# A change to a kernel

A Trainium2 kernel in Tile. Each change is traced through the code before it is run; then its result is given, and at the end why.

## The inputs

From the reference program:

~~~python
D_MODEL = 1024
BATCH = 1
SEQ = 512
DEPTH = 1
N_MEM = 256
NSA_WIDTH = D_MODEL // 2
HG_WIDTH = D_MODEL - NSA_WIDTH
NSA_HEAD_DIM = 64
NSA_HEADS = NSA_WIDTH // NSA_HEAD_DIM
NSA_KV_GROUPS = 2
NSA_HPG = NSA_HEADS // NSA_KV_GROUPS
CMP_BLOCK = 32
CMP_STRIDE = 16
CMP_HIDDEN = 256
SEL_BLOCK = 64
SEL_TOP_N = 16
WINDOW = 512
Q_BLOCK = 128
FORCE_BONUS = 1.0e4
HG_KEY_DIM = 128
HG_VAL_DIM = 128
HG_HEADS = HG_WIDTH // HG_VAL_DIM
HG_CHUNK = 64
XA_HEADS = 4
XA_HEAD_DIM = D_MODEL // XA_HEADS
MOE_GROUPS = 4
MOE_EXPERTS_PER_GROUP = 8
MOE_N_EXPERTS = MOE_GROUPS * MOE_EXPERTS_PER_GROUP
MOE_TOP_K = 2
MOE_D_FF = 512
MOE_BLOCK = 128
DEEPNORM_ALPHA = (2.0 * DEPTH) ** 0.25
DEEPNORM_BETA = (8.0 * DEPTH) ** -0.25
LN_EPS = 1e-5
RMS_EPS = 1e-6
NEG_INF = -1e30
NSA_Q_COLS = NSA_HEADS * NSA_HEAD_DIM
NSA_KV_COLS = NSA_KV_GROUPS * NSA_HEAD_DIM
NSA_GATE_COLS = NSA_HEADS * 3
HG_QF_COLS = HG_HEADS * HG_KEY_DIM
HG_IV_COLS = HG_HEADS * HG_VAL_DIM
~~~

The reference program's inputs, by name, type and shape:

~~~text
x: float32 [1, 512, 1024]
mem: float32 [1, 256, 1024]
w_in: float32 [1, 1024, 3352]
cmp_pe_k: float32 [1, 32, 64]
cmp_pe_v: float32 [1, 32, 64]
cmp_w1_k: float32 [1, 2048, 256]
cmp_w2_k: float32 [1, 256, 64]
cmp_w1_v: float32 [1, 2048, 256]
cmp_w2_v: float32 [1, 256, 64]
nsa_norm_g: float32 [1, 512]
hg_lb_logits: float32 [2, 512]
hg_norm_g: float32 [1, 128]
w_out: float32 [1, 1024, 1024]
ln1_g: float32 [1, 1024]
ln1_b: float32 [1, 1024]
xa_wq: float32 [1, 1024, 1024]
xa_wk: float32 [1, 1024, 1024]
xa_wv: float32 [1, 1024, 1024]
xa_wo: float32 [1, 1024, 1024]
ln2_g: float32 [1, 1024]
ln2_b: float32 [1, 1024]
moe_w_group: float32 [1, 1024, 4]
moe_b_group: float32 [1, 4]
moe_w_expert: float32 [1, 1024, 32]
moe_b_expert: float32 [1, 32]
moe_w_gate: float32 [1, 32, 1024, 512]
moe_w_up: float32 [1, 32, 1024, 512]
moe_w_down: float32 [1, 32, 512, 1024]
ln3_g: float32 [1, 1024]
ln3_b: float32 [1, 1024]
~~~

## The kernel

This version passes the check below. Parts that the changes do not touch are left out, as marked.

~~~python
from contextlib import ExitStack
from itertools import zip_longest
import numpy as np
import concourse.bacc as bacc
import concourse.bass as bass
import concourse.tile as tile
from concourse import mybir
from concourse.bass_utils import run_bass_kernel_spmd
F32 = mybir.dt.float32
F32R = mybir.dt.float32r
BF16 = mybir.dt.bfloat16
I32 = mybir.dt.int32
U8 = mybir.dt.uint8
AF = mybir.ActivationFunctionType
OP = mybir.AluOpType
AX = mybir.AxisListType
P = 128
S = 512
D = 1024
NT = S // P
KD = D // P
NEG = -1e30
ALPHA = 2.0 ** 0.25
LN_EPS = 1e-5
RMS_EPS = 1e-6
NE = 32
FF = 512
MORE = 7
COUNT = "an expert has 512 tokens at most"
FITS = "a block starts below the number of token-expert pairs, 1024"
def body(ctx, tc, A, out):
    nc = tc.nc
    V, SC, PO, PE, SP = nc.vector, nc.scalar, nc.gpsimd, nc.tensor, nc.sync
    const = ctx.enter_context(tc.tile_pool(name="const", bufs=1))
    res = ctx.enter_context(tc.tile_pool(name="res", bufs=1))
    lnp = ctx.enter_context(tc.tile_pool(name="lnp", bufs=4))
    psum = ctx.enter_context(tc.tile_pool(name="psum", bufs=1, space=bass.MemoryType.PSUM))
    cA = ctx.enter_context(ExitStack())
    cna = cA.enter_context(tc.tile_pool(name="cna", bufs=1))
    strm = cA.enter_context(tc.tile_pool(name="strm", bufs=3))
    soft = cA.enter_context(tc.tile_pool(name="soft", bufs=2))
    one = cA.enter_context(tc.tile_pool(name="one", bufs=1))
    cR = ctx.enter_context(ExitStack())
    two = cR.enter_context(tc.tile_pool(name="two", bufs=1, side="right"))
    def slot(tag, name, shape, dt=F32):
        pool = res if tag[0] == "x" else one if tag[0] == "r" else two
        return pool.tile([P] + list(shape), dt, name=name, tag=tag)
    BANKS = {"ps": 4, "pj": 2, "ph": 2}
    turn = [0]
    def bank(name, tag=None):
        if tag is None:
            tag = ("ps", "pj", "ps", "ph", "ps", "pj", "ps", "ph")[turn[0] % 8]
            turn[0] += 1
        return psum.tile([P, 512], F32, name=name, tag=tag, bufs=BANKS[tag])
    def f(ap):
        return ap.bitcast(F32)
    def mm(o, l, r, start, stop):
        PE.matmul(o, l, r, start=start, stop=stop, skip_group_check=True)
    def mm3(o, lh, ll, rh, rl, start, stop):
        mm(o, lh, rh, start, False)
        mm(o, lh, rl, False, False)
        mm(o, ll, rh, False, stop)
    def parts(hi, lo, src, scale=None):
        if scale is None:
            SC.copy(hi, src)
            V.tensor_tensor(lo, src, f(hi), OP.subtract)
        else:
            SC.activation(hi, src, AF.Copy, scale=scale)
            V.scalar_tensor_tensor(lo, src, scale, f(hi), op0=OP.mult, op1=OP.subtract)
# ... lines 70 to 73 left out
    jmp = soft.tile([P, P], F32, name="jmp", tag="Pt")
    PO.iota(jmp, pattern=[[1, P]], base=0, channel_multiplier=-1, allow_small_or_imprecise_dtypes=True)
    ident = const.tile([P, P], F32, name="ident")
    V.tensor_scalar(ident, jmp, 0.0, None, op0=OP.is_equal)
    identb = cna.tile([P, P], BF16, name="identb")
    V.tensor_scalar(identb, jmp, 0.0, None, op0=OP.is_equal)
    maskb = cna.tile([P, P], BF16, name="maskb")
    V.tensor_scalar(maskb, jmp, 0.0, NEG, op0=OP.is_gt, op1=OP.mult)
    before = const.tile([P, P], BF16, name="before")
    V.tensor_scalar(before, jmp, 0.0, None, op0=OP.is_gt)
    lm = cna.tile([P, 8, P], U8, name="lm")
    xor = soft.tile([P, 2, P], I32, name="xor", tag="PT", bufs=3)
# ... lines 86 to 88 left out
    xf = soft.tile([P, 2, P], F32, name="xf", tag="PT", bufs=3)
# ... lines 90 to 96 left out
    onesb = const.tile([P, P], BF16, name="onesb")
    PO.memset(onesb, 1.0)
    ones = cna.tile([P, P], F32, name="ones")
    PO.memset(ones, 1.0)
    epsr = const.tile([P, 2], F32, name="epsr")
    PO.memset(epsr[:, 0:1], RMS_EPS)
    PO.memset(epsr[:, 1:2], LN_EPS)
    sm = soft.tile([48, P], F32, name="sm", tag="Pt")
# ... lines 105 to 111 left out
    def stream(todo, look=2, place={}):
        halves = [(n, a) for n in range(len(todo)) for a in range(2)]
        raws = {}
        for n in range(len(halves) + look):
            if n < len(halves):
                t, a = halves[n]
                w = sum(s.shape[1] for s in todo[t])
                raw = strm.tile([P, 4, w], F32, name="raw", tag="raw", bufs=3)
# ... lines 120 to 124 left out
            if n >= look:
# ... lines 126 to 128 left out
                else:
                    hl = strm.tile([P, 2, 4, raw.shape[2]], F32R, name="hl", tag="hl", bufs=3)
# ... lines 131 to 133 left out
    def proj_T(ws, rhs, outs):
        for a in range(2):
            w = next(ws)
            for c, o in enumerate(outs):
                cs = slice(c * P, (c + 1) * P)
                for k in range(4):
                    n = 4 * a + k
                    mm3(o, w[:, 0, k, cs], w[:, 1, k, cs], rhs(0, n), rhs(1, n), n == 0, n == KD - 1)
    def proj_N(ws, lhs, outs, ends=None):
        for a in range(2):
            w = next(ws)
            for i, o in enumerate(outs):
                for k in range(4):
                    n = 4 * a + k
                    mm3(o, lhs(0, n, i), lhs(1, n, i), w[:, 0, k, :], w[:, 1, k, :], n == 0 and i % 2 == 0, n == KD - 1)
                if a == 1 and ends:
                    ends(i)
    def halves_of_banks(name, n, tag=None):
        bs = [bank(name, tag) for _ in range(n // 2)]
        return bs, [bs[i // 2][:, (i % 2) * 256:(i % 2) * 256 + 256] for i in range(n)]
    def cols(c, n):
        return win[:, c:c + n]
    c0 = 1304
    CF, CQ, CI, CG = c0 + 512, c0, c0 + 1024, c0 + 1536
# ... lines 158 to 170 left out
    def x_rhs(r, n):
        return xT[r][n // 4][:, n % 4, :]
    def x_lhs(r, n, i):
        return xT[r][n // 4][:, n % 4, i * P:(i + 1) * P]
    ps = bank("pssm")
    PE.transpose(ps[:, 0:48], sm, ident[:48, :48])
    smT = cna.tile([P, 48], F32, name="smT")
# ... lines 178 to 180 left out
    lbt = cna.tile([P, 4, 4], F32, name="lbt")
# ... lines 182 to 188 left out
    lb = cna.tile([P, 2, 4], F32, name="lb")
    V.tensor_tensor(lb[:, 0, :], lbt[:, 1, :], lbt[:, 3, :], OP.mult)
    V.tensor_scalar(lb[:, 1, :], lb[:, 0, :], -1.0, 1.0, op0=OP.mult, op1=OP.add)
    CT = slot("r3", "CT", [2, 2, S])
# ... lines 193 to 199 left out
    KK = [slot(f"k{s}", f"KK{s}", [2, 2, S], F32R) for s in range(2)]
# ... lines 201 to 208 left out
    w1 = []
# ... lines 210 to 213 left out
    QS = [slot(f"q{a}", f"QS{a}", [4, S], F32R) for a in range(2)]
# ... lines 215 to 221 left out
    VN = slot("r5", "VN", [2, NT * 256])
    CMs = VN[:, 1].rearrange("p (a c) -> p a c", a=2)
    VN = VN[:, 0].rearrange("p (i c) -> p i c", c=256)
    bs, os_ = halves_of_banks("psv", NT)
    proj_N(ws, x_lhs, os_)
    for n in range(2):
        SC.copy(VN[:, 2 * n:2 * n + 2, :], bs[n].rearrange("p (i c) -> p i c", c=256))
    pg = bank("psg")
    proj_T(ws, x_rhs, [pg])
    gT = soft.tile([24, S], F32, name="gT", tag="Pt")
    SC.copy(gT, pg[0:24, :])
    ps = bank("psg2")
    for i in range(NT):
        PE.transpose(ps[:, i * 24:(i + 1) * 24], gT[:, i * P:(i + 1) * P], ident[:24, :24])
    G = cna.tile([P, NT, 24], F32, name="G")
    V.tensor_scalar(G, ps[:, 0:96].rearrange("p (i c) -> p i c", c=24), -80.0, None, op0=OP.max)
    SC.activation(G, G, AF.Exp, scale=-1.0)
    V.tensor_scalar(G, G, 1.0, None, op0=OP.add)
    V.reciprocal(G, G)
# ... lines 241 to 252 left out
    w2 = []
    for s, nm in enumerate(("k", "v")):
        t = spare[:, 1024 + s * 256:1280 + s * 256].rearrange("p (c m) -> p c m", m=P)
        for r in range(2):
            SP.dma_start(t[:, :, r * 64:(r + 1) * 64], A[f"cmp_w2_{nm}"][0].rearrange("(c p) d -> p c d", p=P))
        w2.append(t)
    for jq in range(4):
        for j in range(4):
            for s in range(2):
                mm(psc[s * 64:(s + 1) * 64, 0:256], Bt[s][:, 4 * jq + j, :], w1[jq][:, s, j, :], jq == 0 and j == 0,
                   jq == 3 and j == 3)
    hid = soft.tile([P, 2, 256], F32, name="hid", tag="PT", bufs=3)
    hid, hu = hid[:, 0], hid[:, 1]
    SC.copy(hid, psc[:, 0:256])
    V.tensor_tensor(hu, hid, hid, OP.mult)
    V.tensor_scalar(hu, hu, 0.044715, 1.0, op0=OP.mult, op1=OP.add)
    V.tensor_tensor(hu, hu, hid, OP.mult)
    V.tensor_scalar(hu, hu, -20.0, None, op0=OP.max)
    SC.activation(hu, hu, AF.Exp, scale=-2.0 * float(np.sqrt(2.0 / np.pi)))
    V.tensor_scalar(hu, hu, 1.0, None, op0=OP.add)
    V.reciprocal(hu, hu)
    V.tensor_tensor(hid, hid, hu, OP.mult)
    ps = bank("pshT", "ph")
    for c in range(2):
        PE.transpose(ps[:, c * P:(c + 1) * P], hid[:, c * P:(c + 1) * P], ident)
    hT = spare[:, 256:512].rearrange("p (c t) -> p c t", t=P)
    V.tensor_copy(hT, ps[:, 0:256].rearrange("p (c t) -> p c t", t=P))
# ... lines 280 to 282 left out
    ps = bank("pskc", "ph")
    for c in range(2):
        mm(ps[:, 0:64], w2[0][:, c, :], hT[:, c, 0:64], c == 0, c == 1)
    KC = slot("r2", "KC", [2, 8, P], F32R)
    PO.memset(f(KC), 0.0)
    for hh in range(8):
        g, q = hh // 4, hh % 4
        qs = slice(32 * q, 32 * q + 32)
        parts(KC[:, 0, hh, qs], KC[:, 1, hh, qs], ps[:, 32 * g:32 * g + 32])
    VC = cna.tile([P, 2, 2, P], F32, name="VC")
    PO.memset(VC, 0.0)
    for g in range(2):
        ps = bank("psvc", "ph")
        for c in range(2):
            mm(ps[:, 0:64], hv[:, g, c].rearrange("p a b -> p (a b)"), w2[1][:, c, 0:64], c == 0, c == 1)
        for q in range(4):
            r = slice(32 * q, 32 * q + 32)
            V.tensor_copy(VC[r, g, q // 2, (q % 2) * 64:(q % 2) * 64 + 64], ps[r, 0:64])
    cval, cneg = (spare[:, c:c + P].rearrange("p (i n) -> p i n", n=32) for c in (0, 128))
# ... lines 302 to 305 left out
    CC = slot("r3", "CC", [2, 2, S])
    ScT, PcT = CC[:, 0], CC[:, 1]
    for g in range(2):
        ps = bank("psct", "ph")
        for q in range(4):
            for r in range(2):
                mm(ps, KC[:, r, 4 * g + q, :], QS[g][:, q, :], q == 0 and r == 0, q == 3 and r == 1)
        SC.copy(ScT[:, g, :], ps)
    for i in range(NT):
        ps = bank("psc2", "ph")
        for g in range(2):
            PE.transpose(ps[:, g * P:(g + 1) * P], ScT[:, g, i * P:(i + 1) * P], ident)
        sc_ = spare[:, 1536 + (i % 2) * 256:1792 + (i % 2) * 256].rearrange("p (h n) -> p h n", n=32)
        st = soft.tile([P, 3, 8], F32, name="sct")
# ... lines 320 to 330 left out
        ps = bank("psc3", "ph")
        for g in range(2):
            PE.transpose(ps[:, g * P:(g + 1) * P], sc_[:, 4 * g:4 * g + 4, :].rearrange("p h n -> p (h n)"), ident)
        SC.copy(PcT[:, :, i * P:(i + 1) * P], ps[:, 0:256].rearrange("p (g t) -> p g t", t=P))
    offp = [0, 128, 384, 768]
    offt = {0: 0, 1: 512, 3: 896, 2: 1024}
    ON = slot("x1", "ON", [4, S])
    def nsa_pair(hp):
# ... lines 339 to 341 left out
        for b in range(2):
            for r in range(2):
                h = 2 * hp + r
                Pt = soft.tile([P, 1280], F32, name="Pt")
                st = soft.tile([P, 3, 4], F32, name="st")
# ... lines 347 to 363 left out
                PT = soft.tile([P, 1280], F32, name="PT", bufs=3)
                for js in ((0,), (1, 3), (2,)):
                    ps = bank("pspt", "ps")
                    c = 0
                    for j in js:
                        for i in range(j, NT):
                            PE.transpose(ps[:, c:c + P], Pt[:, offp[i] + j * P:offp[i] + (j + 1) * P], ident)
                            c += P
                    o0 = offt[js[0]]
                    (V.tensor_copy if js[0] == 1 else SC.copy)(PT[:, o0:o0 + c], ps[:, 0:c])
                PTs[r] = PT
                yield
            for j in range(NT):
                for r in range(2):
                    n = (NT - j) * P
                    mm(oT[r * 64:(r + 1) * 64, j * P:S], VN[:, j, b * P + g * 64:b * P + g * 64 + 64],
                       PTs[r][:, offt[j]:offt[j] + n], b == 0 and j == 0, False)
        mm(oT, VC[:, g, hp % 2, :], PcT[:, g, :], False, True)
        SC.copy(ON[:, hp, :], oT)
    Q0 = slot("x0", "Q0", [4, S])
    F_ = slot("r0", "F", [4, S])
    K_ = slot("r1", "K", [4, S])
    def hgrn_f():
        for c in range(2):
            pf = [bank("psf", "pj") for _ in range(2)]
            proj_T(ws, x_rhs, pf)
            hs = slice(2 * c, 2 * c + 2)
            for n in range(2):
                V.tensor_scalar(K_[:, 2 * c + n, :], pf[n], -43.0, None, op0=OP.max)
            SC.activation(K_[:, hs], K_[:, hs], AF.Exp, scale=-1.0)
            SC.activation(K_[:, hs], K_[:, hs], AF.Ln, bias=1.0)
            SC.activation(K_[:, hs], K_[:, hs], AF.Exp, scale=-1.0)
            for n in range(2):
                h = 2 * c + n
# ... lines 398 to 400 left out
    def hgrn_q():
        for c in range(2):
            pf = [bank("psq", "pj") for _ in range(2)]
            proj_T(ws, x_rhs, pf)
            for n in range(2):
                SC.copy(Q0[:, 2 * c + n], pf[n])
    HI = slot("r4", "HI", [NT, 512])
    def hgrn_i():
        for c in range(2):
            bs, os_ = halves_of_banks("psi", NT, "pj")
            proj_N(ws, x_lhs, os_)
            for n in range(2):
                SC.copy(HI[:, 2 * n:2 * n + 2, c * 256:(c + 1) * 256], bs[n].rearrange("p (i c) -> p i c", c=256))
    KL = K_
    OH = Q0
    def hgrn_head(h):
        ATT = soft.tile([P, 1280], F32, name="ATT")
        AD = ATT[:, 0:S].rearrange("p (a t) -> p a t", t=P)
        PO.memset(AD, 0.0)
        def level_out(n, lhs, rhs):
            ps = bank("psl", "ph")
            for a in range(4):
                ts = slice(a * P, (a + 1) * P)
                mm(ps[:, ts], lhs[:, ts], rhs[:, ts], a == 0, a == 3)
            V.copy_predicated(AD, lm[:, n, :].unsqueeze(1).to_broadcast([P, 4, P]),
                              ps.rearrange("p (a t) -> p a t", t=P))
        qu, kl, cm = QU[:, h], KL[:, h], F_[:, h]
        CM = CMs[:, h % 2]
# ... lines 429 to 442 left out
        QK = soft.tile([P, 3, P], F32, name="QK", tag="Pt")
        Qx, Kx = QK[:, 0:2], QK[:, 2]
        SC.copy(Qx[:, 0, :], qu[:, 2 * P:3 * P])
        V.tensor_scalar(Qx[:, 1, :], qu[:, 3 * P:4 * P], cm[:, 2:3], None, op0=OP.mult)
        V.tensor_scalar(Kx, kl[:, 0:P], cm[:, 1:2], None, op0=OP.mult)
        qx = Qx.rearrange("p a t -> p (a t)")
        ps = bank("psx", "ph")
# ... lines 450 to 453 left out
        mm(ps2[:, 0:2 * P], kl[:, P:2 * P], qx, True, True)
        SC.copy(ATT[:, 4 * P:8 * P], ps)
        SC.copy(ATT[:, 8 * P:10 * P], ps2[:, 0:2 * P])
        po = bank("pso", "ph")
        for j in range(NT):
            hi = HI[:, j, h * P:(h + 1) * P]
            mm(po[:, j * P:(j + 1) * P], hi, AD[:, j, :], j == 0, False)
            if j < 3:
                c = (4 * P, 8 * P, 7 * P)[j]
                mm(po[:, (j + 1) * P:S], hi, ATT[:, c:c + (3 - j) * P], False, j == 2)
        SC.copy(OH[:, h, :], po)
    QU = slot("r2", "QU", [4, S])
    def nsa(hp):
        for _ in nsa_pair(hp):
            pass
    def hgrn(*heads):
        for _ in zip_longest(*[hgrn_head(h) for h in heads]):
            pass
# ... lines 472 to 482 left out
    def rms(pr, n):
        rr = soft.tile([P, S], F32, name="rr", tag="PT", bufs=3)
        SC.activation(rr, pr, AF.Ln, scale=1.0 / n, bias=epsr[:, 0:1])
        SC.activation(rr, rr, AF.Exp, scale=-0.5)
        return rr
    pr = bank("psr")
    for c in range(4):
        sq = soft.tile([P, S], F32, name="sq", tag="PT", bufs=3)
# ... lines 491 to 493 left out
    for c in range(4):
        V.scalar_tensor_tensor(ON[:, c, :], ON[:, c, :], nsag[:, c:c + 1], rr, op0=OP.mult, op1=OP.mult)
    SC.copy(mix[0][0], ON)
    V.tensor_tensor(mix[1][0], ON, f(mix[0][0]), OP.subtract)
    HG = slot("r3", "HG", [4, S])
# ... lines 499 to 507 left out
    V.tensor_scalar(sg, HG, -43.0, None, op0=OP.max)
    SC.activation(sg, sg, AF.Exp, scale=-1.0)
    SC.activation(sg, sg, AF.Ln, bias=1.0)
    SC.activation(sg, sg, AF.Exp, scale=-1.0)
    PO.tensor_tensor(sg, sg, HG, OP.mult)
    for h in range(4):
        sq = soft.tile([P, S], F32, name="sq2", tag="PT", bufs=3)
# ... lines 515 to 519 left out
        V.tensor_tensor(OH[:, h], OH[:, h], sg[:, h], OP.mult)
        SC.copy(mix[0][1][:, h], OH[:, h])
        V.tensor_tensor(mix[1][1][:, h], OH[:, h], f(mix[0][1][:, h]), OP.subtract)
    def bcast_rows(t, names):
        for n, nm in enumerate(names):
            SP.dma_start(t[:, n, :], A[nm].to_broadcast([P, D]))
        return t
    stats = {}
    def statistics(xs, i, c, key, n):
        if (key, i) not in stats:
            stats[key, i] = lnp.tile([P, 4, 6], F32, name="bst")[:, 0:n, :]
        V.bn_stats(stats[key, i][:, c, :], xs)
    def residual(xs, ps, i, c, key):
        V.scalar_tensor_tensor(xs, xs, ALPHA, ps, op0=OP.mult, op1=OP.add)
        statistics(xs, i, c, key, 4)
    def layer_norm(xt, gb, i, key, spread=False):
        ag = lnp.tile([P, 2], F32, name="bag")
        rs = lnp.tile([P, 1], F32, name="brs")
        V.bn_aggr(ag, stats[key, i].rearrange("p a b -> p (a b)"))
        if spread:
            V.tensor_scalar(ag[:, 0:1], ag[:, 0:1], -1.0, None, op0=OP.mult)
            SC.activation(xt, xt, AF.Identity, bias=ag[:, 0:1])
            PO.tensor_tensor(xt, xt, gb[:, 0, :], OP.mult)
        else:
            V.scalar_tensor_tensor(xt, xt, ag[:, 0:1], gb[:, 0, :], op0=OP.subtract, op1=OP.mult)
        SC.activation(rs, ag[:, 1:2], AF.Ln, bias=epsr[:, 1:2])
        SC.activation(rs, rs, AF.Exp, scale=-0.5)
        V.scalar_tensor_tensor(xt, xt, rs, gb[:, 1, :], op0=OP.mult, op1=OP.add)
    x1 = [slot(f"x{a}", f"x1{a}", [2, D]) for a in range(2)]
# ... lines 549 to 551 left out
    def wcols(nm):
        return [[A[nm][0][:, c * 256:(c + 1) * 256]] for c in range(4)]
    def tok(x, i):
        return x[i // 2][:, i % 2, :]
    ws = stream(wcols("w_out"))
    for c in range(4):
        bs, os_ = halves_of_banks("psm", NT)
        cs = slice(c * 256, (c + 1) * 256)
        proj_N(ws, lambda r, n, i: mix[r][n // 4][:, n % 4, i * P:(i + 1) * P], os_,
               lambda i: residual(tok(x1, i)[:, cs], os_[i], i, c, 1))
    for _ in ws:
        pass
    for i in range(NT):
        layer_norm(tok(x1, i), gb1, i, 1)
    mn = slot("r0", "mn", [2, D])
    for m in range(2):
        SP.dma_start(mn[:, m, :], A["mem"][0, m * P:(m + 1) * P, :])
    mT = [slot(f"r{3 + r}", f"mT{r}", [KD, 256], F32R) for r in range(2)]
    for m in range(2):
        for a in range(2):
            ps = bank("psmt")
            for k in range(4):
                PE.transpose(ps[:, k * P:(k + 1) * P], mn[:, m, (4 * a + k) * P:(4 * a + k + 1) * P], ident)
            ks, ts = slice(4 * a, 4 * a + 4), slice(m * P, (m + 1) * P)
            parts(mT[0][:, ks, ts], mT[1][:, ks, ts], ps.rearrange("p (k t) -> p k t", t=P))
    XV = [slot(f"r{r}", f"XV{r}", [2, D], F32R) for r in range(2)]
    ws = stream(wcols("xa_wv") + wcols("xa_wk") + wcols("xa_wq"))
    for c in range(4):
        bs, os_ = halves_of_banks("psxv", 2)
        proj_N(ws, lambda r, n, m: mT[r][:, n, m * P:(m + 1) * P], os_)
        cs = slice(c * 256, (c + 1) * 256)
        parts(XV[0][:, :, cs], XV[1][:, :, cs], bs[0].rearrange("p (m c) -> p m c", c=256))
    XK = [slot(f"k{r}", f"XK{r}", [KD, 256], F32R) for r in range(2)]
    for c in range(4):
        ps = [bank("psxk") for _ in range(2)]
# ... lines 587 to 590 left out
    for i in range(NT):
        for a in range(2):
            ps = bank("pst")
            for k in range(4):
                PE.transpose(ps[:, k * P:(k + 1) * P], tok(x1, i)[:, (4 * a + k) * P:(4 * a + k + 1) * P], ident)
            ts = slice(i * P, (i + 1) * P)
            parts(x1T[0][a][:, :, ts], x1T[1][a][:, :, ts], ps.rearrange("p (k t) -> p k t", t=P))
    XO = []
    for h in range(4):
        XQ = slot(f"q{h % 2}", "XQ", [2, 2, S], F32R)
# ... lines 601 to 604 left out
        Px = soft.tile([P, 1280], F32, name="Px", tag="Pt")[:, 0:1024].rearrange("p (i m) -> p i m", m=256)
        st = soft.tile([P, 3, 4], F32, name="st")
        for i in range(NT):
            ps = bank("psxs", "ps")
            for kk in range(2):
                n = 2 * h + kk
                ts = slice(i * P, (i + 1) * P)
                mm3(ps[:, 0:256], XQ[:, 0, kk, ts], XQ[:, 1, kk, ts], XK[0][:, n, :], XK[1][:, n, :], kk == 0, kk == 1)
            V.tensor_reduce(st[:, 0, i:i + 1], ps[:, 0:256], AX.X, OP.max, negate=True)
# ... lines 614 to 616 left out
        PXT = [soft.tile([P, 1280], F32R, name=f"PXT{r}", tag="PT", bufs=3)[:, 0:1024].rearrange("p (m t) -> p m t", t=S)
               for r in range(2)]
        for m in range(2):
            ps = bank("psxp", "ph")
            for i in range(NT):
                PE.transpose(ps[:, i * P:(i + 1) * P], Px[:, i, m * P:(m + 1) * P], ident)
            parts(PXT[0][:, m, :], PXT[1][:, m, :], ps)
        xo = slot(f"r{2 + h}", "XO", [2, 2, S], F32R)
        for kk in range(2):
            n = 2 * h + kk
            ps = bank("psxo", "ph")
            for m in range(2):
                cs = slice(n * P, (n + 1) * P)
                mm3(ps, XV[0][:, m, cs], XV[1][:, m, cs], PXT[0][:, m, :], PXT[1][:, m, :], m == 0, m == 1)
            parts(xo[:, 0, kk, :], xo[:, 1, kk, :], ps)
# ... lines 632 to 634 left out
    cR.close()
    wsrc = [(e, kind, hf) for e in range(NE) for kind in "gud" for hf in range(2)]
    W = {}
    ringA = ctx.enter_context(tc.tile_pool(name="ringA", bufs=1, side="right", reuse_waits="tile"))
    ring = [(ringA, n) for n in range(8)]
    sent = [0]
    def next_place(shape, name):
        pool, place = ring[sent[0] % len(ring)]
        sent[0] += 1
        return pool.tile([P] + shape, F32, name=name, tag=f"w{place}")
    def pump(n=6):
        for e, kind, hf in wsrc[sent[0]:sent[0] + n]:
            t = next_place([2, D] if kind == "d" else [4, FF], f"w{kind}")
            if kind == "d":
                src = A["moe_w_down"][0, e, hf * 256:(hf + 1) * 256, :]
            else:
                src = A["moe_w_gate" if kind == "g" else "moe_w_up"][0, e, hf * 512:(hf + 1) * 512, :]
            SP.dma_start(t, src.rearrange("(k p) c -> p k c", p=P))
            W[e, kind, hf] = t
    def more(ctx):
        assert sent[0] == len(ring)
        pool = ctx.enter_context(tc.tile_pool(name="ringB", bufs=1, reuse_waits="tile"))
        ring.extend((pool, n) for n in range(MORE))
        pump(MORE)
    gb2 = bcast_rows(slot("r0", "gb2", [2, D]), ("ln2_g", "ln2_b"))
    ws = stream(wcols("xa_wo"), place={7: "r1"})
    x2 = x1
    def o_lhs(r, n, i):
        return XO[n // 2][:, r, n % 2, i * P:(i + 1) * P]
    for c in range(2):
        bs, os_ = halves_of_banks("psm", NT)
        cs = slice(c * 256, (c + 1) * 256)
        proj_N(ws, o_lhs, os_, lambda i: residual(tok(x2, i)[:, cs], os_[i], i, c, 2))
    w4 = [next(ws) for _ in range(4)]
    for _ in ws:
        pass
    pump(8)
    x2d = ctx.enter_context(tc.tile_pool(name="x2d", bufs=1, space=bass.MemoryType.DRAM)).tile([S, D], F32, name="x2d")
    scratch = soft.tile([P, 1280], F32, name="scratch", tag="PT", bufs=3)
# ... lines 674 to 680 left out
    for i in range(NT):
        ps = bank("psm", "ps")
        for c in range(2):
            for k in range(KD):
                w = w4[2 * c + k // 4]
                mm3(ps[:, c * 256:(c + 1) * 256], o_lhs(0, k, i), o_lhs(1, k, i), w[:, 0, k % 4, :], w[:, 1, k % 4, :],
                    c == 0 and k == 0, c == 1 and k == KD - 1)
        for c in range(2):
            residual(tok(x2, i)[:, (2 + c) * 256:(3 + c) * 256], ps[:, c * 256:(c + 1) * 256], i, 2 + c, 2)
        layer_norm(tok(x2, i), gb2, i, 2, i < 3)
        SC.dma_start(x2d[i * P:(i + 1) * P, :], tok(x2, i))
        xt = soft.tile([P, 1280], F32, name="x2T", tag="Pt")[:, 0:D].rearrange("p (k t) -> p k t", t=P)
        for a in range(2):
            ps = bank("psxt", "pj")
            for k in range(4):
                PE.transpose(ps[:, k * P:(k + 1) * P], tok(x2, i)[:, (4 * a + k) * P:(4 * a + k + 1) * P], ident)
            SC.copy(xt[:, 4 * a:4 * a + 4, :], ps.rearrange("p (k t) -> p k t", t=P))
        ps = bank("pslg", "ph")
        for k in range(KD):
            mm(ps[:, 0:36], xt[:, k, :], wr[:, k, :], k == 0, k == KD - 1)
        V.tensor_tensor(route.lg[:, i, :], ps[:, 0:36], br, OP.add)
        if i % 2:
            route(i - 1, i + 1)
    cA.close()
    moe(ctx, tc, A, out, x2, x2d, locals())
class Router:
    def __init__(self, nc, pool, scratch):
        self.nc = nc
        used = [0]
        def t(n, shape, dt=F32):
            return pool.tile([P] + shape, dt, name=n, bufs=1)
        def s(n):
            used[0] += n
            return scratch[:, used[0] - n:used[0]]
        self.io = s(32)
        nc.gpsimd.iota(self.io, pattern=[[1, 32]], base=0, channel_multiplier=0, allow_small_or_imprecise_dtypes=True)
# ... lines 717 to 727 left out
    def __call__(self, i0, i1):
        V, s, k = self.nc.vector, slice(i0, i1), i1 - i0
        def bc(ap, n):
            return ap[:, s].unsqueeze(2).to_broadcast([P, k, n])
        def row(ap, n):
            return ap.unsqueeze(1).to_broadcast([P, k, n])
        def first(vals, mx, n, oh, after=None):
            t = self.tmp[:, s, 0:n]
            V.tensor_tensor(t, vals, bc(mx, n), OP.is_equal)
            V.scalar_tensor_tensor(t, t, -float(n), row(self.io[:, 0:n], n), op0=OP.mult, op1=OP.add)
            V.tensor_reduce(self.idx[:, s], t, AX.X, OP.min)
            V.tensor_tensor(oh[:, s], row(self.ion[n], n), bc(self.idx, n), OP.is_equal)
            if after is not None:
                V.tensor_tensor(after, row(self.ion[n], n), bc(self.idx, n), OP.is_gt)
        gl, el, em = self.lg[:, s, 0:4], self.lg[:, s, 4:36], self.em[:, s]
        V.tensor_reduce(self.gm[:, s], gl, AX.X, OP.max)
# ... lines 744 to 755 left out
def moe(ctx, tc, A, out, x2, x2d, env):
    nc = tc.nc
    V, SC, PO, PE, SP = nc.vector, nc.scalar, nc.gpsimd, nc.tensor, nc.sync
    bank, ident, before, onesb, f = (env[k] for k in ("bank", "ident", "before", "onesb", "f"))
    tok, mm, pump, W, route, residual, layer_norm = (env[k] for k in ("tok", "mm", "pump", "W", "route", "residual", "layer_norm"))
    env["more"](ctx)
    mc = ctx.enter_context(tc.tile_pool(name="mc", bufs=1, reuse_waits="tile"))
    XG = mc.tile([P, KD, 1088], F32, name="XG")
    regs = mc.tile([1, 5, 32], I32, name="regs")
    RW = mc.tile([96, S], F32R, name="RW")
    id3 = mc.tile([96, 32], F32, name="id3")
    bi = mc.tile([P, 8], I32, name="bi")
    base = mc.tile([P, 8], F32, name="base")
    cG = ExitStack()
    gp = cG.enter_context(tc.tile_pool(name="gp", bufs=1, reuse_waits="tile"))
    c128 = gp.tile([P, 8], F32, name="c128")
    PO.iota(c128, pattern=[[P, 8]], base=0, channel_multiplier=0, allow_small_or_imprecise_dtypes=True)
    ios = gp.tile([P, P], BF16, name="ios")
    PO.iota(ios, pattern=[[1, P]], base=0, channel_multiplier=0, allow_small_or_imprecise_dtypes=True)
    tid = gp.tile([P, NT, 2], BF16, name="tid")
# ... lines 776 to 787 left out
    for c, t in ((128, asg), (160, route.below)):
        for j in range(NT):
            mm(psr[:, c:c + 32], onesb, t[:, j, :], False, c == 160 and j == NT - 1)
    pos = gp.tile([P, 2, NT, 32], F32, name="pos")
    d = gp.tile([P, 2, NT], F32, name="d")
    dc = gp.tile([P, 8, 2, NT], F32, name="dc")
# ... lines 794 to 797 left out
    for c in range(8):
        ohc = gp.tile([P, 2, NT, P], BF16, name="ohc", bufs=2)
        ps = bank("psid", "ph")
        for n in range(2):
            for i in range(NT):
                V.tensor_scalar(ohc[:, n, i], ios, dc[:, c, n, i:i + 1], None, op0=OP.is_equal)
                mm(ps[:, 0:2], ohc[:, n, i], tid[:, i], n == 0 and i == 0, n == 1 and i == NT - 1)
        idx = gp.tile([P, 1], I32, name="idx", bufs=8)
        t2 = gp.tile([P, 2], F32, name="t2", bufs=2)
        V.tensor_copy(t2, ps[:, 0:2])
        V.tensor_tensor(idx, t2[:, 0:1], t2[:, 1:2], OP.add)
        xg = gp.tile([P, D], F32, name="xg", bufs=5)
        PO.indirect_dma_start(out=xg, out_offset=None, in_=x2d, in_offset=bass.IndirectOffsetOnAxis(ap=idx, axis=0))
        for a in range(2):
            ps = bank("psgt", ("ps", "pj")[a])
            for k in range(4):
                PE.transpose(ps[:, k * P:(k + 1) * P], xg[:, (4 * a + k) * P:(4 * a + k + 1) * P], ident)
            (SC.copy if a else V.tensor_copy)(XG[:, 4 * a:4 * a + 4, c * P:(c + 1) * P],
                                              ps.rearrange("p (k t) -> p k t", t=P))
    cnt = gp.tile([P, 2, 32], F32, name="cnt")
# ... lines 818 to 821 left out
    ov = gp.tile([1, 5, 32], F32, name="ov")
    n128, left, kind, both, more32 = (ov[:, n] for n in range(5))
    V.tensor_scalar(n128, cnt[0:1, :], 128.5, None, op0=OP.is_ge)
    for n in (256, 384):
        V.scalar_tensor_tensor(n128, cnt[0:1, :], n + 0.5, n128, op0=OP.is_ge, op1=OP.add)
    V.scalar_tensor_tensor(left, n128, -128.0, cnt[0:1, :], op0=OP.mult, op1=OP.add)
    V.tensor_scalar(kind, left, 64.5, None, op0=OP.is_ge)
    V.scalar_tensor_tensor(kind, left, 96.5, kind, op0=OP.is_ge, op1=OP.add)
    V.tensor_tensor(both, n128, kind, OP.add)
    V.tensor_scalar(more32, cnt[0:1, :], 32.5, None, op0=OP.is_ge)
    for n, o in enumerate((n128, kind, both, more32)):
        V.tensor_copy(regs[:, 1 + n, :], o)
    R = gp.tile([P, NT, 32], F32, name="R")
    V.tensor_tensor(R, psr[:, 0:128].rearrange("p (i e) -> p i e", e=32), sta.unsqueeze(1).to_broadcast([P, NT, 32]), OP.subtract)
    def bc(ap, n):
        return ap.unsqueeze(2).to_broadcast([P, NT, n])
    gs, gw, ex, w1, w2 = (gp.tile([P, NT], F32, name=f"r{n}") for n in range(5))
    gl = route.lg[:, :, 0:4]
    V.tensor_tensor(gl, gl, bc(route.gm, 4), OP.subtract)
    SC.activation(gl, gl, AF.Exp)
    V.tensor_reduce(gs, gl, AX.X, OP.add)
    V.reciprocal(gw, gs)
    V.tensor_tensor(ex, route.m2, route.m1, OP.subtract)
    SC.activation(ex, ex, AF.Exp)
    V.tensor_scalar(w1, ex, 1.0, None, op0=OP.add)
    V.reciprocal(w1, w1)
    V.tensor_tensor(w1, w1, gw, OP.mult)
    V.tensor_tensor(w2, w1, ex, OP.mult)
    V.scalar_tensor_tensor(R, R, 1.0, asg, op0=OP.add, op1=OP.mult)
    V.tensor_scalar(R, R, -1.0, None, op0=OP.add)
    Wt = gp.tile([P, NT, 32], F32, name="Wt")
    V.tensor_tensor(Wt, oh[:, 0], bc(w1, 32), OP.mult)
    V.tensor_tensor(pos[:, 0], oh[:, 1], bc(w2, 32), OP.mult)
    V.tensor_tensor(Wt, Wt, pos[:, 0], OP.add)
    for r in range(3):
        V.tensor_copy(id3[32 * r:32 * r + 32, :], ident[0:32, 0:32])
    for src, r in ((R, 64), (Wt, 0)):
        ps = bank("psrt", "ph")
        for i in range(NT):
            PE.transpose(ps[0:32, i * P:(i + 1) * P], src[:, i, :], ident)
        SC.copy(RW[r:r + 32, :], ps[0:32, :])
        if src is Wt:
            V.tensor_tensor(RW[32:64, :], ps[0:32, :], f(RW[0:32, :]), OP.subtract)
    PO.iota(bi, pattern=[[0, 8]], base=0, channel_multiplier=1)
    V.tensor_scalar(bi[:, 0:1], bi[:, 0:1], 63, None, op0=OP.bitwise_and)
    V.tensor_copy(base, bi)
    for n in range(5):
        V.tensor_scalar(base[:, 1 + n:2 + n], base[:, 1 + n:2 + n], 64.0 + 128 * n, None, op0=OP.add)
    for i in range(NT):
        SC.activation(tok(x2, i), tok(x2, i), AF.Copy, scale=ALPHA)
    cG.close()
    ms = ctx.enter_context(tc.tile_pool(name="ms", bufs=2, reuse_waits="tile"))
    def big(tag):
        return ms.tile([P, D], F32, name=tag, tag=tag, bufs=1)
    def block(e, xe, Y, row, M, meanwhile=None):
        w = 1024 * M // P
        C = [slice(q * M, q * M + M) for q in range(P // M)]
        ps = bank("psgu", "pj")
        for k in range(KD):
            for c in range(0, w, 256):
                for q, r in enumerate(C):
                    kind, o = ("gu"[q // 2], (q % 2) * 256) if M == 32 else ("gu"[c // 256], q * 256)
                    mm(ps[r, c:c + 256], xe[:, k, :], W[e, kind, k // 4][:, k % 4, o:o + 256], k == 0 and c == 0,
                       k == KD - 1 and c == w - 256)
        gate, up = (ps[0:64, 0:256], ps[64:P, 0:256]) if M == 32 else (ps[:, 0:256], ps[:, 256:512])
        hs = ms.tile([P, 256], F32, name="hs", bufs=1)
        o = P - 2 * M
        hs = hs[o:P, :]
        SC.activation(hs, gate, AF.Silu)
        V.tensor_tensor(hs, hs, up, OP.mult)
        if meanwhile:
            meanwhile()
        pt = bank("psht", "ph")
        for j in range(2):
            PE.transpose(pt[:, j * 2 * M:(j + 1) * 2 * M], hs[:, j * P:(j + 1) * P], ident[o:P, o:P])
        hT = ms.tile([P, 2, P], F32, name="hT", bufs=1)[:, :, 0:2 * M]
        V.tensor_copy(hT, pt[:, 0:4 * M].rearrange("p (j s) -> p j s", s=2 * M))
        ps = bank("psy", "ph")
        for c in range(4):
            for q, r in enumerate(C):
                mm(ps[r, 0:w], hT[:, c % 2, (c // 2) * M:(c // 2) * M + M],
                   W[e, "d", c // 2][:, c % 2, q * w:(q + 1) * w], c == 0, c == 3)
        for q, r in enumerate(C):
            SC.copy(Y[row:row + M, q * w:(q + 1) * w], ps[r, 0:w])
    def block128(e, xe, ws):
        pg, pu = bank("psg", "pj"), bank("psu", "pj")
        for o, kind in ((pg, "g"), (pu, "u")):
            for k in range(KD):
                mm(o, xe[:, k, :], W[e, kind, k // 4][:, k % 4, :], k == 0, k == KD - 1)
        t = big("Yl")
        hs, hT = t[:, 0:FF], t[:, FF:2 * FF].rearrange("p (j s) -> p j s", s=P)
        SC.activation(hs, pg, AF.Silu)
        V.tensor_tensor(hs, hs, pu, OP.mult)
        pt = bank("psht", "ph")
        for c in range(4):
            PE.transpose(pt[:, c * P:(c + 1) * P], hs[:, c * P:(c + 1) * P], ident)
        V.tensor_copy(hT, pt.rearrange("p (j s) -> p j s", s=P))
        py = [bank("psy2", "pj") for _ in range(2)]
        for dh in range(2):
            for c in range(4):
                mm(py[dh], hT[:, c, :], W[e, "d", c // 2][:, c % 2, dh * 512:(dh + 1) * 512], c == 0, c == 3)
        Yh, Yl = parts_of_Y()
        for dh in range(2):
            cs = slice(dh * 512, (dh + 1) * 512)
            SC.activation(Yh[:, cs], py[dh], AF.Copy, scale=ws)
            V.scalar_tensor_tensor(Yl[:, cs], py[dh], ws, f(Yh[:, cs]), op0=OP.mult, op1=OP.subtract)
        return Yh, Yl
    def parts_of_Y():
        return (ms.tile([P, D], F32R, name="Yh", tag="Yh", bufs=1), ms.tile([P, D], F32R, name="Ylo", tag="Ylo", bufs=1))
    def onehot(e, n, m, b, Cp, ws):
        r = slice(0, n)
        sel = ms.tile([96, m, P // m], F32R, name="sel", tag="sel", bufs=1)
        V.tensor_copy(sel, id3[:, e:e + m].unsqueeze(2).to_broadcast([96, m, P // m]))
        sel = sel.rearrange("p a b -> p (a b)")
        pr = bank("psrk", "ps")
        mm(pr, sel[64:96, :], RW[64:96, :], True, True)
        V.tensor_scalar(Cp[r, :], pr[r, :], b, None, op0=OP.is_equal)
        pw = bank("pswt", "ps")
        mm(pw, sel[0:64, :], RW[0:64, :], True, True)
        jk = big("Yl")[:, 0:S]
        V.scalar_tensor_tensor(jk[r, :], pw[r, :], 1.0, f(Cp[r, :]), op0=OP.mult, op1=OP.mult, accum_out=ws[r, :])
    def split(n, Y, ws):
        r = slice(0, n)
        Yh, Yl = parts_of_Y()
        SC.activation(Yh[r, :], Y[r, :], AF.Copy, scale=ws[r, :])
        V.scalar_tensor_tensor(Yl[r, :], Y[r, :], ws[r, :], f(Yh[r, :]), op0=OP.mult, op1=OP.subtract)
        return Yh, Yl
    def combine(n, Yh, Yl, Cp, key=None):
        r = slice(0, n)
        for i in range(NT):
            for dh in range(2):
                ps = bank("pscb", "ps")
                cs = slice(dh * 512, (dh + 1) * 512)
                mm(ps, Cp[r, i * P:(i + 1) * P], Yh[r, cs], True, False)
                mm(ps, Cp[r, i * P:(i + 1) * P], Yl[r, cs], False, True)
                xs = tok(x2, i)[:, cs]
                V.tensor_tensor(xs, ps, xs, OP.add)
                if key:
                    env["statistics"](xs, i, dh, key, 2)
    def tiles(n):
        return ms.tile([P, S], F32R, name=f"Cp{n}", bufs=1), ms.tile([P, 1], F32, name=f"ws{n}", bufs=1)
    def reg(n, e, top, **kw):
        return nc.values_load(regs[0:1, n, e:e + 1], min_val=0, max_val=top, skip_runtime_bounds_check_because=FITS, **kw)
    def at(off, n):
        return bass.ds(nc.s_assert_within(off, 0, 1088 - n, skip_runtime_bounds_check_because=FITS), n)
    def gather(xe, off, n):
        V.tensor_copy(xe, XG[:, :, at(off, n)])
        return xe
    def blocks128(e, off, b):
        Cp, ws = tiles(1)
        bs = ms.tile([P, 1], F32, name="bs", bufs=1)
        if isinstance(b, int):
            V.tensor_copy(bs, base[:, b + 1:b + 2])
        else:
            V.tensor_copy(bs, base[:, bass.ds(nc.s_assert_within(b + 1, 1, 4, skip_runtime_bounds_check_because=COUNT), 1)])
        onehot(e, P, 1, bs, Cp, ws)
        xe = gather(big("Y1").rearrange("p (k t) -> p k t", t=P), off + (b * 128 + 64), P)
        Yh, Yl = block128(e, xe, ws)
        combine(P, Yh, Yl, Cp)
    def block_small(e, off, n128, M):
        Cp, ws = tiles(1)
        bs = ms.tile([P, 1], F32, name="bs", bufs=1)
        V.tensor_copy(bs, base[:, bass.ds(nc.s_assert_within(n128 + 1, 1, 5, skip_runtime_bounds_check_because=COUNT), 1)])
        onehot(e, M, 1, bs[0:M, :], Cp, ws)
        xe = gather(big("Y1")[:, 0:KD * M].rearrange("p (k t) -> p k t", t=M), off + (n128 * 128 + 64), M)
        Y = big("Yl")
        block(e, xe, Y, 0, M)
        Yh, Yl = split(M, Y, ws)
        combine(M, Yh, Yl, Cp)
    def later_blocks(e):
        n = reg(3, e, 6)
        with tc.If(n > 0):
            off, n128, kind = reg(0, e, 1024), reg(1, e, 3), reg(2, e, 2)
            with tc.If(kind == 1):
                block_small(e, off, n128, 32)
            with tc.If(kind == 2):
                block_small(e, off, n128, 64)
            with tc.If(n128 > 0):
                blocks128(e, off, 0)
                with tc.If(n128 > 1):
                    with tc.For_i(1, n128) as b:
                        blocks128(e, off, b)
    def first_slots(e):
        return gather(ms.tile([P, KD, 64], F32, name="xe"), reg(0, e, 1024, engines=[mybir.EngineType.DVE]), 64)
    Y = big("Y0")
    PO.memset(Y, 0.0)
    xe = first_slots(0)
    last = None
    for e in range(NE):
        n = reg(4, e, 1)
        if e % 2:
            Cp, ws = ms.tile([P, S], F32R, name="Cp", bufs=1), ms.tile([P, 1], F32, name="ws", bufs=1)
            onehot(e - 1, P, 2, base[:, 0:1], Cp, ws)
        xe_, xe = xe, first_slots(e + 1) if e < NE - 1 else None
        then, last = last, None
        with tc.If(n > 0) as large:
            block(e, xe_, Y, e % 2 * 64, 64, then)
        with large.Else():
            block(e, xe_[:, :, 0:32], Y, e % 2 * 64, 32, then)
        later_blocks(e)
        pump()
        if e % 2:
            Yh, Yl = split(P, Y, ws)
            last = lambda key=None, Yh=Yh, Yl=Yl, Cp=Cp: combine(P, Yh, Yl, Cp, key)
    gb3 = env["bcast_rows"](env["next_place"]([2, D], "gb3"), ("ln3_g", "ln3_b"))
    SC.preload_act_table_set("natural_log_exp_and_others")
    last(3)
    for i in range(NT):
        layer_norm(tok(x2, i), gb3, i, 3)
        SP.dma_start(out[0, i * P:(i + 1) * P, :], tok(x2, i))
ARGS = ["x", "mem", "w_in", "cmp_pe_k", "cmp_pe_v", "cmp_w1_k", "cmp_w2_k", "cmp_w1_v", "cmp_w2_v", "nsa_norm_g",
        "hg_lb_logits", "hg_norm_g", "w_out", "ln1_g", "ln1_b", "xa_wq", "xa_wk", "xa_wv", "xa_wo", "ln2_g", "ln2_b",
        "moe_w_group", "moe_b_group", "moe_w_expert", "moe_b_expert", "moe_w_gate", "moe_w_up", "moe_w_down",
        "ln3_g", "ln3_b"]
def build(nc, shapes):
    aps = {n: nc.dram_tensor(f"in_{n}_dram", shapes[n], F32, kind="ExternalInput").ap() for n in ARGS}
    o = nc.dram_tensor("out_0_dram", (1, S, D), F32, kind="ExternalOutput").ap()
    with tile.TileContext(nc) as tc, ExitStack() as ctx:
        pass
        body(ctx, tc, aps, o)
def kernel(**inputs):
    arrays = {n: np.ascontiguousarray(inputs[n]) for n in ARGS}
    nc = bacc.Bacc("TRN2", target_bir_lowering=False, num_devices=1)
    build(nc, {n: a.shape for n, a in arrays.items()})
    r = run_bass_kernel_spmd(nc, [{f"in_{n}_dram": a for n, a in arrays.items()}], core_ids=[0])
    return r.results[0]["out_0_dram"]
~~~

## The check

Each version is built for the chip and then run in the instruction-level simulator with its race detector on. The run must end, and the outputs must be finite and agree with the reference within bounds. A version can fail by a data race, a semaphore race, a deadlock, NaN or inf, wrong values, a read of memory that it has not written, or a refusal by the build. The simulator fills memory that was never written with NaN and refuses most reads of bytes that still belong to an earlier tile. Tile gives a tile its slot at its first write; tiles of one tag take their slots in the order in which the code first writes them, while other ready work may be reordered; a deadlock over slots is found when the kernel is built. The race detector takes semaphore waits and drains, with what follows from them, as order. Queue order serves between TensorE's matmuls and transposes, except in the row-tile case below; on another engine it does not order a compute instruction's write after an earlier compute instruction's read, whatever the distance. It also counts as data races, when nothing orders them, two engines on one PSUM bank and 32-partition quadrant, reads included; two matmuls from different row tiles of one tiling mode into one bank and quadrant; and two Pool instructions in which different Q7 cores both read or both write the same 16 partitions, the cores being counted from each operand's start partition. A wait on an engine's compute instruction covers its earlier compute instructions. Most reads of SBUF or PSUM bytes last written under another tensor's name are refused, padding included.

## Change 1, to the kernel above

~~~diff
--- before.py
+++ after.py
@@ -867,13 +867,11 @@
     V.tensor_copy(base, bi)
     for n in range(5):
         V.tensor_scalar(base[:, 1 + n:2 + n], base[:, 1 + n:2 + n], 64.0 + 128 * n, None, op0=OP.add)
-    for i in range(NT):
-        SC.activation(tok(x2, i), tok(x2, i), AF.Copy, scale=ALPHA)
     cG.close()
     ms = ctx.enter_context(tc.tile_pool(name="ms", bufs=2, reuse_waits="tile"))
     def big(tag):
         return ms.tile([P, D], F32, name=tag, tag=tag, bufs=1)
-    def block(e, xe, Y, row, M, meanwhile=None):
+    def gate_up(e, xe, hs, M):
         w = 1024 * M // P
         C = [slice(q * M, q * M + M) for q in range(P // M)]
         ps = bank("psgu", "pj")
@@ -881,28 +879,30 @@
             for c in range(0, w, 256):
                 for q, r in enumerate(C):
                     kind, o = ("gu"[q // 2], (q % 2) * 256) if M == 32 else ("gu"[c // 256], q * 256)
-                    mm(ps[r, c:c + 256], xe[:, k, :], W[e, kind, k // 4][:, k % 4, o:o + 256], k == 0 and c == 0,
+                    mm(ps[r, c:c + 256], xe[:, k, 0:M], W[e, kind, k // 4][:, k % 4, o:o + 256], k == 0 and c == 0,
                        k == KD - 1 and c == w - 256)
         gate, up = (ps[0:64, 0:256], ps[64:P, 0:256]) if M == 32 else (ps[:, 0:256], ps[:, 256:512])
-        hs = ms.tile([P, 256], F32, name="hs", bufs=1)
-        o = P - 2 * M
-        hs = hs[o:P, :]
+        hs = hs[P - 2 * M:P, :]
         SC.activation(hs, gate, AF.Silu)
         V.tensor_tensor(hs, hs, up, OP.mult)
-        if meanwhile:
-            meanwhile()
+    def down(e, hs, Y, row, M):
+        w = 1024 * M // P
+        o = P - 2 * M
         pt = bank("psht", "ph")
         for j in range(2):
-            PE.transpose(pt[:, j * 2 * M:(j + 1) * 2 * M], hs[:, j * P:(j + 1) * P], ident[o:P, o:P])
+            PE.transpose(pt[:, j * 2 * M:(j + 1) * 2 * M], hs[o:P, j * P:(j + 1) * P], ident[o:P, o:P])
         hT = ms.tile([P, 2, P], F32, name="hT", bufs=1)[:, :, 0:2 * M]
         V.tensor_copy(hT, pt[:, 0:4 * M].rearrange("p (j s) -> p j s", s=2 * M))
         ps = bank("psy", "ph")
         for c in range(4):
-            for q, r in enumerate(C):
+            for q in range(P // M):
+                r = slice(q * M, q * M + M)
                 mm(ps[r, 0:w], hT[:, c % 2, (c // 2) * M:(c // 2) * M + M],
                    W[e, "d", c // 2][:, c % 2, q * w:(q + 1) * w], c == 0, c == 3)
-        for q, r in enumerate(C):
-            SC.copy(Y[row:row + M, q * w:(q + 1) * w], ps[r, 0:w])
+        for q in range(P // M):
+            SC.copy(Y[row:row + M, q * w:(q + 1) * w], ps[q * M:q * M + M, 0:w])
+    def hidden():
+        return ms.tile([P, 256], F32, name="hs", bufs=1)
     def block128(e, xe, ws):
         pg, pu = bank("psg", "pj"), bank("psu", "pj")
         for o, kind in ((pg, "g"), (pu, "u")):
@@ -963,6 +963,8 @@
     def reg(n, e, top, **kw):
         return nc.values_load(regs[0:1, n, e:e + 1], min_val=0, max_val=top, skip_runtime_bounds_check_because=FITS, **kw)
     def at(off, n):
+        if isinstance(off, int):
+            return slice(off, off + n)
         return bass.ds(nc.s_assert_within(off, 0, 1088 - n, skip_runtime_bounds_check_because=FITS), n)
     def gather(xe, off, n):
         V.tensor_copy(xe, XG[:, :, at(off, n)])
@@ -985,7 +987,9 @@
         onehot(e, M, 1, bs[0:M, :], Cp, ws)
         xe = gather(big("Y1")[:, 0:KD * M].rearrange("p (k t) -> p k t", t=M), off + (n128 * 128 + 64), M)
         Y = big("Yl")
-        block(e, xe, Y, 0, M)
+        hs = hidden()
+        gate_up(e, xe, hs, M)
+        down(e, hs, Y, 0, M)
         Yh, Yl = split(M, Y, ws)
         combine(M, Yh, Yl, Cp)
     def later_blocks(e):
@@ -1003,23 +1007,33 @@
                         blocks128(e, off, b)
     def first_slots(e):
         return gather(ms.tile([P, KD, 64], F32, name="xe"), reg(0, e, 1024, engines=[mybir.EngineType.DVE]), 64)
+    def by_size(n, do, *args):
+        with tc.If(n > 0) as large:
+            do(*args, 64)
+        with large.Else():
+            do(*args, 32)
     Y = big("Y0")
     PO.memset(Y, 0.0)
-    xe = first_slots(0)
+    xe = gather(ms.tile([P, KD, 64], F32, name="xe"), 0, 64)
     last = None
     for e in range(NE):
         n = reg(4, e, 1)
         if e % 2:
             Cp, ws = ms.tile([P, S], F32R, name="Cp", bufs=1), ms.tile([P, 1], F32, name="ws", bufs=1)
             onehot(e - 1, P, 2, base[:, 0:1], Cp, ws)
-        xe_, xe = xe, first_slots(e + 1) if e < NE - 1 else None
-        then, last = last, None
-        with tc.If(n > 0) as large:
-            block(e, xe_, Y, e % 2 * 64, 64, then)
-        with large.Else():
-            block(e, xe_[:, :, 0:32], Y, e % 2 * 64, 32, then)
         later_blocks(e)
-        pump()
+        hs = hidden()
+        by_size(n, gate_up, e, xe, hs)
+        if e == 0:
+            for i in range(NT):
+                SC.activation(tok(x2, i), tok(x2, i), AF.Copy, scale=ALPHA)
+        pump(4)
+        if last:
+            last()
+            last = None
+        xe = first_slots(e + 1) if e < NE - 1 else None
+        by_size(n, down, e, hs, Y, e % 2 * 64)
+        pump(2)
         if e % 2:
             Yh, Yl = split(P, Y, ws)
             last = lambda key=None, Yh=Yh, Yl=Yl, Cp=Cp: combine(P, Yh, Yl, Cp, key)
~~~

### Trace

1. The hunks, in order.
- Hunk 1: removes the `ALPHA` scaling of `tok(x2, i)` before `cG.close()`; renames `block` to `gate_up`, with `hs` as an argument.
- Hunk 2: stationary operand becomes `xe[:, k, 0:M]`; the second half becomes `down` (banks "ph", tile `hT`); `hidden()` makes tile `hs`, bufs=1.
- Hunk 3: `at` returns a plain slice for an int offset.
- Hunk 4: `block_small` calls `hidden`, `gate_up`, `down`.
- Hunk 5: `by_size`; first gather from offset 0; the loop order becomes `onehot`, `later_blocks`, `gate_up`, scaling at e == 0, `pump(4)`, `last()`, gather, `down`, `pump(2)`. Touches tags Cp, ws, hs, Yh, Ylo, xe and the weight ring.

2. The split itself. For M = 32, `o` = 64: `gate_up` writes `hs[64:128]`, `down` reads `hs[64:128, j*128:(j+1)*128]` with `ident[64:128, 64:128]`. For M = 64 both use all 128 partitions. Both `by_size` calls test the same `n`, so `down` reads only rows its `gate_up` wrote. `xe[:, k, 0:32]` equals the old `xe_[:, :, 0:32]` indexed at k. The `ps` slices in `down` equal the old `C[q]`.

3. Slots of hs and xe. `later_blocks(e)` makes and finishes its own `hs` in `block_small` before the outer `hs = hidden()` is first written, and the outer one is last read in `down(e)`, ahead of `later_blocks(e+1)`. One slot is enough. Tag xe has two slots: xe for e+1 is gathered after `gate_up(e)`, the last reader of xe for e. The offset 0 for expert 0 replaces `regs[0:1, 0, 0]`; the lines forming the starts (818 to 821) are left out.

4. The moved scaling. Does x2 get written between the old and the new place? `later_blocks(0)` now stands before `if e == 0:`. Inside it `block_small` and `blocks128` call `combine`, which does `V.tensor_tensor(xs, ps, xs, OP.add)`. It runs when `reg(3, 0, 6)` > 0, where `both = n128 + kind`. The later blocks start at slot 64 (`n128 * 128 + 64`); with `cnt` as used there, `kind` rises when `left` ≥ 64.5. If expert 0 runs a later block, its contribution is added first and then multiplied by ALPHA = 1.189, a finite wrong value. 1024 pairs over 32 experts average 32, so this needs a skewed routing. A data-dependent fault, possible but not certain. The `x2d` store reads x2 before the scaling in program order, a dependency Tile tracks.

5. The weight ring. It holds 8 + 7 = 15 places; load j goes to place j mod 15, each tag one slot. Order per expert: g0, g1, u0, u1, d0, d1, so expert e has loads 6e to 6e+5. `sent` is 15 at loop entry.
- e = 0: `pump(4)` sends loads 15 to 18 into places 0 to 3, held by g and u of expert 0. Their readers, `later_blocks(0)` and `gate_up(0)`, are already written. `pump(2)` sends 19, 20 into places 4, 5 (d of expert 0), after `down(0)`.
- e = 10: loads 75 to 78 replace 60 to 63, then 79, 80 replace 64, 65; all are expert 10's and finished. This is likely why `later_blocks` was moved ahead of `pump(4)`: the loads wait for its reads of g and u.
- e = 29: `sent` = 189; `pump(4)` finds 189 to 191 only, `sent` stays 192. `gb3` takes place 192 mod 15 = 12, held by load 177 of expert 29, long free.
Expert e+1 needs loads up to 6e+11, below 6e+15. The ring closes.

6. The slot of Cp. `Cp = ms.tile([P, S], F32R, name="Cp", bufs=1)` is made at each odd e and first written in `onehot` by `V.tensor_scalar(Cp[r, :], ...)`. It is read by `combine` through `last`.
- e = 1: Cp(1) written at the top; `last` set at the bottom.
- e = 2: `last()` runs after `pump(4)`, reads Cp(1), is cleared.
- e = 3: Cp(3) written; Cp(1) has no reader left.
- e = 31: Cp(31) read by `last(3)` after the loop.
`ws` is last read in `split` of the same trip. The later blocks use `Cp1`, `ws1`, other tags. No cycle here.

7. The slots of Yh and Ylo. `parts_of_Y` makes tiles with `tag="Yh", bufs=1` and `tag="Ylo", bufs=1`. Three callers: `split` at the end of odd e, `split(M, Y, ws)` in `block_small`, and `block128`.
Old order: e = 1 ends with `split` writing Yh(1); at e = 2, `then` runs `combine` inside `block`, in both arms, and only afterwards `later_blocks(2)` makes new Yh tiles. The slot was free.
New order at e = 2: `later_blocks(2)` comes first. It traces `block_small(2, ..., 32)`, whose `split` writes a new Yh by `SC.activation(Yh[r, :], Y[r, :], AF.Copy, scale=ws[r, :])`. Yh(1) is still to be read by `last()`, four statements later, in `mm(ps, Cp[r, ...], Yh[r, cs], True, False)`. The new tile needs the only slot while Yh(1) holds it.

8. Can `last()` be moved ahead of the `If` to free the slot? Tile may reorder ready work, but `combine` inside the `If` does `V.tensor_tensor(xs, ps, xs, OP.add)` on every `tok(x2, i)[:, cs]`, and the `combine` of `last()` reads and writes the same eight pieces later in program order. The chain:
- the adds of `last()` follow the adds of the inner `combine` (read after write on x2);
- those follow matmuls that read the new Yh;
- the new Yh's first write waits for the release of Yh(1), that is for all eight matmul pairs of `last()`.
The matmuls alone cannot run ahead either: their "ps" tiles are first written after those inside the `If`, and tiles of one tag take their slots in that order. So even the first pair waits for the `If` block, which holds the inner `combine`. Besides, an `If` block is scheduled as one unit, and its `onehot` needs "ps" banks too. The cycle is closed, and it is traced whether or not the branch would run. It recurs at e = 4, 6, up to 30, and for Ylo alike.

9. The other tags. "Yl" is used inside `onehot`, `block128` and `block_small` and carries nothing across trips; "Y0" is one tile throughout, read by `split` at odd e before `down(e+1)` rewrites rows 0 to 63. No new engine or memory pairing appears: the scaling is the same ScalarE instruction on SBUF. No tile is added, so space is unchanged.

10. Weighing. The slot cycle on Yh and Ylo at e = 2 follows from the printed order alone, does not depend on data, and a deadlock over slots is found when the kernel is built. It ranks first. The late scaling of step 4 would give wrong values only if expert 0 runs a later block, and only after a build. The forecast is a deadlock reported at build, at the first `split` inside `later_blocks(2)`.

Verdict before the run: it deadlocks (chance of passing: 5 in 100).

### Result

The version deadlocked.

~~~text
DeadlockException: Deadlock detected!
Tile wu_7296 (needed by I-7297, InstDMACopy from kernel.py::652) is waiting for a slot of tag 'w4' of pool 'ringB' (bufs=1); all of that tag's slots are held by wg_5149.
Tile wd_7298 (needed by I-7299, InstDMACopy from kernel.py::652) is waiting for a slot of tag 'w5' of pool 'ringB' (bufs=1); all of that tag's slots are held by wg_5151.
Tile wd_7300 (needed by I-7301, InstDMACopy from kernel.py::652) is waiting for a slot of tag 'w6' of pool 'ringB' (bufs=1); all of that tag's slots are held by wu_5153.
Tile xe_7929 (needed by I-7933, InstTensorCopy from kernel.py::970) is waiting for a slot of tag 'xe' (without tag= or offset=, a tile's tag is its name) of pool 'ms' (bufs=2); all of that tag's slots are held by xe_6718, xe_7336.
Tile Yh_6889 (needed by I-6788, BassTileConditionalBlock from kernel.py::997) is waiting for a slot of tag 'Yh' (without tag= or offset=, a tile's tag is its name) of pool 'ms' (bufs=1); all of that tag's slots are held by Yh_6770.
Tile wg_7302 (needed by I-7303, InstDMACopy from kernel.py::652) is waiting for a slot of tag 'w0' of pool 'ringA' (bufs=1); all of that tag's slots are held by wu_6117.
Tile wg_7384 (needed by I-7385, InstDMACopy from kernel.py::652) is waiting for a slot of tag 'w1' of pool 'ringA' (bufs=1); all of that tag's slots are held by wd_6119.
Tile wu_7386 (needed by I-7387, InstDMACopy from kernel.py::652) is waiting for a slot of tag 'w2' of pool 'ringA' (bufs=1); all of that tag's slots are held by wd_6121.
Tile wu_7921 (needed by I-7922, InstDMACopy from kernel.py::652) is waiting for a slot of tag 'w3' of pool 'ringA' (bufs=1); all of that tag's slots are held by wg_6123.
Tile wd_7923 (needed by I-7924, InstDMACopy from kernel.py::652) is waiting for a slot of tag 'w4' of pool 'ringA' (bufs=1); all of that tag's slots are held by wg_6173.
[cut]
~~~

## Trying a fix

Step 7 found this fault: `Yh_6889`, needed by the conditional block at line 997, `with tc.If(n > 0)` in `later_blocks`, waits for the one slot of tag 'Yh', held by `Yh_6770` for the pending `last()`. The ring and 'xe' waits follow. Step 4's late scaling is mended too.

~~~diff
--- before.py
+++ after.py
@@ -986,7 +986,8 @@
         V.tensor_copy(bs, base[:, bass.ds(nc.s_assert_within(n128 + 1, 1, 5, skip_runtime_bounds_check_because=COUNT), 1)])
         onehot(e, M, 1, bs[0:M, :], Cp, ws)
-        xe = gather(big("Y1")[:, 0:KD * M].rearrange("p (k t) -> p k t", t=M), off + (n128 * 128 + 64), M)
+        t = big("Y1")
+        xe = gather(t[:, 0:KD * M].rearrange("p (k t) -> p k t", t=M), off + (n128 * 128 + 64), M)
         Y = big("Yl")
-        hs = hidden()
+        hs = t[:, 768:D]
         gate_up(e, xe, hs, M)
         down(e, hs, Y, 0, M)
@@ -1022,5 +1023,4 @@
             Cp, ws = ms.tile([P, S], F32R, name="Cp", bufs=1), ms.tile([P, 1], F32, name="ws", bufs=1)
             onehot(e - 1, P, 2, base[:, 0:1], Cp, ws)
-        later_blocks(e)
         hs = hidden()
         by_size(n, gate_up, e, xe, hs)
@@ -1028,8 +1028,9 @@
             for i in range(NT):
                 SC.activation(tok(x2, i), tok(x2, i), AF.Copy, scale=ALPHA)
-        pump(4)
         if last:
             last()
             last = None
+        later_blocks(e)
+        pump(4)
         xe = first_slots(e + 1) if e < NE - 1 else None
         by_size(n, down, e, hs, Y, e % 2 * 64)
~~~

`last()` now frees Yh and Ylo before `later_blocks(e)`, and the scaling precedes its adds. `pump(4)` still follows every gate and up reader. The outer `hs` lives across `later_blocks`, so `block_small` takes columns 768 to 1023 of "Y1", clear of `xe`, which ends at column 512 at most. No space is added. The remaining risk is a fault the deadlock hid, perhaps in tiles shared by separate conditional blocks. Chance of passing: 82 in 100.

The patched version passed the check.

The run confirms that the build gets past the slots and that the check passes; the patched version was not run on a chip. The patch cures the fault for the check. It gives up the place of `later_blocks(e)` ahead of `gate_up`, and keeps `last()` between the halves. The hunks were not tested singly, so no run shows the scaling's fault; it is read from the printed order of `later_blocks(0)` and the scaling.

## Why change 1 failed

The rule comes from the message and the code: a tag with one slot takes a new tile only after the holder's last reader. A reader that stands later in program order and itself waits for the new tile's block can never release it. Before the change these lines were protected by `then` running inside `block`, before `later_blocks(e)`.

On a chip. The build stops while the instructions are being ordered, so no program exists and nothing reaches a chip.

The trace in hindsight. Steps 7 and 8 decided it, and the message confirms the tag and that a conditional block is the waiter. Step 8's cycle holds: the "ps" tiles of `last()` are first written after those inside the `If`, so already its first matmul pair waits for the block.

Step 3's offset 0 and step 4's meaning of `cnt` rested on left-out lines; the patched version keeps offset 0. Step 4's late scaling never ran, and the patched order removes it. The ring and `xe` waits in the message do not refute steps 3 and 5; they likely stall behind the block.

To carry over. When a change reorders a loop body that defers a reader to the next trip, list each tag with a tile that is live across the trip boundary and count its slots. A block moved ahead of that reader, conditional blocks included, may make tiles of the same tag only if enough slots are free for them, or if the reader can finish without waiting for that block.
